# A change to a kernel

A Trainium2 kernel in raw Bass. Each change is traced through the code before it is run; then its result is given, and at the end why.

## The inputs

From the reference program:

~~~python
D_MODEL = 1024
BATCH = 1
SEQ = 128
DEPTH = 1
DEC_BATCH = 1
DEC_SEQ = 512
PAST_LEN = 128
GRID_W = 64
EPS = 1e-6
FOURIER_GROUPS = 8
FOURIER_GROUP_DIM = 128
FOURIER_DIM = FOURIER_GROUPS * FOURIER_GROUP_DIM
D_INNER = 2 * D_MODEL
HEAD_DIM = 64
N_HEADS = D_INNER // HEAD_DIM
N_GROUPS = 4
HEADS_PER_GROUP = N_HEADS // N_GROUPS
D_STATE = 128
GN = N_GROUPS * D_STATE
CONV_DIM = D_INNER + 2 * GN
CONV_W = 5
CHUNK = 128
COL_Z = FOURIER_DIM
COL_XBC = COL_Z + D_INNER
COL_DT = COL_XBC + CONV_DIM
COL_GATE = COL_DT + 2 * N_HEADS
D_IN_PROJ = COL_GATE + 2 * D_MODEL
PEER_HEADS = 8
N_KEYS = 128
N_EXPERTS = N_KEYS * N_KEYS
D_KEY = 256
HALF_KEY = D_KEY // 2
TOPK = 16
TOKEN_BLOCK = 128
kernel_name = 'hybrid_fnet_ssd_peer_diffusion_step'
_drawn_inputs = setup_inputs
def setup_inputs(seed: int = 0) -> dict:
    key = jax.random.key(seed)
    ks = jax.random.split(key, 32)
    f32 = jnp.float32
    nrm = lambda k, shape, s: jax.random.normal(k, shape, f32) * s
    dt0 = jnp.exp(jax.random.uniform(ks[14], (DEPTH, 2, N_HEADS), f32, np.log(1e-3), np.log(1e-1)))
    return {
        'x_prompt': nrm(ks[0], (BATCH, SEQ, D_MODEL), 1.0),
        'x_sample': nrm(ks[1], (DEC_BATCH, DEC_SEQ, D_MODEL), 1.0),
        'state_ssd': nrm(ks[2], (DEC_BATCH, DEPTH, 2, N_HEADS, HEAD_DIM, D_STATE), 0.1),
        'c': nrm(ks[3], (DEC_BATCH, D_MODEL), 1.0),
        'c_ctx': nrm(ks[4], (D_MODEL,), 1.0),
        'w_ada': nrm(ks[5], (DEPTH, D_MODEL, 6 * D_MODEL), 0.3 * D_MODEL ** -0.5),
        'b_ada': nrm(ks[6], (DEPTH, 6 * D_MODEL), 0.02),
        'norm_mix_pre': 1.0 + nrm(ks[7], (DEPTH, D_MODEL), 0.02),
        'norm_mix_post': 1.0 + nrm(ks[8], (DEPTH, D_MODEL), 0.02),
        'norm_ffn_pre': 1.0 + nrm(ks[9], (DEPTH, D_MODEL), 0.02),
        'norm_ffn_post': 1.0 + nrm(ks[10], (DEPTH, D_MODEL), 0.02),
        'w_in': nrm(ks[11], (DEPTH, D_MODEL, D_IN_PROJ), D_MODEL ** -0.5),
        'w_conv': nrm(ks[12], (DEPTH, CONV_W, CONV_DIM), CONV_W ** -0.5),
        'b_conv': nrm(ks[13], (DEPTH, CONV_DIM), 0.02),
        'a_log': jnp.log(jax.random.uniform(ks[15], (DEPTH, 2, N_HEADS), f32, 1.0, 16.0)),
        'dt_bias': dt0 + jnp.log(-jnp.expm1(-dt0)),
        'd_skip': 1.0 + nrm(ks[16], (DEPTH, 2, N_HEADS), 0.1),
        'ssd_norm': 1.0 + nrm(ks[17], (DEPTH, D_INNER), 0.02),
        'w_fourier': nrm(ks[18], (DEPTH, FOURIER_DIM, D_MODEL), FOURIER_DIM ** -0.5),
        'w_ssd_out': nrm(ks[19], (DEPTH, D_INNER, D_MODEL), D_INNER ** -0.5),
        'w_out': nrm(ks[20], (DEPTH, D_MODEL, D_MODEL), D_MODEL ** -0.5),
        'peer_query': nrm(ks[21], (DEPTH, D_MODEL, PEER_HEADS * D_KEY), D_MODEL ** -0.5),
        'peer_sub_keys': nrm(ks[22], (DEPTH, PEER_HEADS, 2, N_KEYS, HALF_KEY), HALF_KEY ** -0.5),
        'peer_u': nrm(ks[23], (DEPTH, N_EXPERTS, D_MODEL), D_MODEL ** -0.5),
        'peer_v': nrm(ks[24], (DEPTH, N_EXPERTS, D_MODEL), D_MODEL ** -0.5),
    }
def setup_inputs(seed=0):
    import zlib
    import numpy as np
    out = dict(_drawn_inputs(seed))
    spreads = {}
    factors = {'state_ssd': 3.555,
     'norm_mix_post': 4.766,
     'norm_ffn_post': 8.0,
     'd_skip': 2.868,
     'ssd_norm': 4.597}
    for name, (base, spread) in spreads.items():
        noise = np.random.default_rng([zlib.crc32(name.encode()), seed]).standard_normal(out[name].shape)
        drawn = base * np.exp(spread * noise) if base else spread * noise
        out[name] = __import__('jax').numpy.asarray(drawn.astype(out[name].dtype))
    for name, factor in factors.items():
        out[name] = (out[name] * factor).astype(out[name].dtype)
    return out
~~~

## The kernel

This version passes the check below. Parts that the changes do not touch are left out, as marked.

~~~python
from contextlib import ExitStack, contextmanager
import numpy as np
import concourse.bass as bass
from concourse import mybir
from concourse.bass import ds
F32 = mybir.dt.float32
BF16 = mybir.dt.bfloat16
U32 = mybir.dt.uint32
I32 = mybir.dt.int32
ACT = mybir.ActivationFunctionType
ALU = mybir.AluOpType
AX = mybir.AxisListType
P = 128
# ... lines 14 to 28 left out
PH, TOPK, NKEY = 8, 16, 128
# ... lines 30 to 44 left out
def product_numbers():
    q, first = 10, {}
    for who, name in TAIL:
        if name[0] != "Q":
            first[who, name] = q
            q += len(TILES[who])
    return first
# ... lines 52 to 54 left out
def gate_numbers():
    n, first = 0, {}
    for who, name in TAIL:
        if name[:2] in ("Z0", "Z1", "Z2", "Z3", "GA", "SO"):
            first[who, name] = n
            n += len(TILES[who])
    return first
# ... lines 62 to 83 left out
CSTEPS = PH * TOPK + LEAD
# ... lines 85 to 88 left out
def gates_before():
    at, done, s = {}, 0, 0
    places = [(name, i) for name in WITH if name[:2] != "WO" for i in range(4)]
    for name, i in places + [(name, i) for i in range(4) for name in ("WO0", "WO1")]:
        at[name, i] = []
        while done >= TOPK * (s + 1):
# ... lines 95 to 99 left out
PICKS = PH * TOPK
# ... lines 101 to 105 left out
    seen, number, before = {}, [], []
# ... lines 107 to 114 left out
ASTEPS = 2 * PICKS + APART_LEAD
CTX_BESIDE = (5, 5, 5, 5, 4, 4, 0, 0)
APART_BESIDE = (0, 0, 0, 0, 0, 4, 8, 8)
APART_TOP_BESIDE = {3: 0, 5: 1, 7: 2}
APART_TOP_AT = {16 * n - 9: n for n in range(3, 2 * PH)}
APART_EARLY = 20
SOFTMAX_AT = 8
UNITS = 32
UNIT = 8
APART_BUILD = [int(u % 8 in (1, 4, 7)) for u in range(UNITS)]
APART_BETWEEN = 104
HALF = NKEY // 2
FIRST_ORDER = list(range(0, 32)) + list(range(56, 64)) + list(range(32, 56))
SECOND_ORDER = list(range(HALF))
NSLOT = 6
BLOCKS = ([("u", i) for i in FIRST_ORDER]
          + [blk for i in SECOND_ORDER for blk in (("v", i), ("u", HALF + i))]
          + [("v", HALF + i) for i in SECOND_ORDER])
B_SLOT = ([n % NSLOT for n in range(HALF)] + [n % NSLOT for n in range(2 * HALF)] + [n % NSLOT for n in range(HALF)])
B_TURN, B_BEFORE = turns(B_SLOT)
B_NUMBER = {blk: n for n, blk in enumerate(BLOCKS)}
U_ORDER = FIRST_ORDER + [HALF + i for i in SECOND_ORDER]
# ... lines 137 to 139 left out
START_1 = sum(APART_BESIDE) + APART_EARLY
START_BETWEEN = START_1 + sum(APART_BUILD)
START_LAST = START_BETWEEN + APART_BETWEEN
def gates_of_apart():
    at = {}
    for n in range(2 * PH):
        step = after_step(n)
        if step < START_1:
            where = ("first", 52 + 2 * n)
        elif step < START_BETWEEN:
            where = ("build", (step - START_1) * UNITS // sum(APART_BUILD))
        elif step < START_LAST:
            where = ("between", (step - START_BETWEEN) * HALF // APART_BETWEEN)
# ... lines 153 to 157 left out
GROUPS, IN_GROUP = 8, 2 * P // 8
CHUNK = 4
MULT_LAG = 20
def mults_at():
    at = {}
    for n in range(HALF):
        at.setdefault(START_BETWEEN + (MULT_LAG + n) * APART_BETWEEN // HALF, []).append(n)
    return at
MULTS_AT = mults_at()
PAIRS = ((6, 7), (0, 1), (2, 3))
NORM_STEP = max(PICKS + APART_LEAD, START_LAST)
NORM_TOPS = PH + min(n for j, n in APART_TOP_AT.items() if j > NORM_STEP)
RESULT_1_AT = NORM_STEP + 8
BESIDE = {2: 3, 5: 4, 8: 5}
THIRDS = (0, 3, 6, KT)
COPY_AT = {u + 1: i for u, i in BESIDE.items()}
# ... lines 174 to 187 left out
    def __call__(self, ins, wait=None):
# ... lines 189 to 196 left out
        start, before = self.n, self.marks
# ... lines 198 to 202 left out
def layer_kernel(nc, a, outs):
    y_out, st_out = outs
    with ExitStack() as ctx:
        def sb(name, shape, dt=F32):
            return ctx.enter_context(nc.sbuf_tensor(name, shape, dt))
        def sem(name):
            return ctx.enter_context(nc.semaphore(name))
        bank = [ctx.enter_context(nc.psum_tensor(f"bank{i}", [P, 512], F32)) for i in range(8)]
        shp = sb("shape_consts", [P, 7, P])
        sel = sb("sel_sb", [P, HEADS])
        ident, tri, ones = shp[:, 0, :], [shp[:, 1, :], shp[:, 2, :]], shp[:, 3, :]
        identb = sb("identb", [P, P], BF16)
        maskb = sb("maskb", [P, 2, P], BF16)
        eps = sb("eps", [P, 1])
        cond = sb("cond_sb", [P, KT, 2])
        adab = sb("adab_sb", [P, 48])
        mod = sb("mod", [P, 48, 2])
        norms = sb("norms_sb", [P, 4, KT])
        scl = sb("scl", [P, 4, KT, 2])
        ssdn = sb("ssdn_sb", [P, 16])
        convw = sb("convw_sb", [P, 24, TAPS])
        convb = sb("convb_sb", [P, 24])
        hrow = sb("hrow", [P, 3, 2 * HEADS])
        dsum = sb("dsum", [P, HEADS])
# ... lines 227 to 232 stand in the diff
            o = int(kb * KB)
            assert o + n <= 200 * KB, (kb, n)
            return arena[:, o:o + n]
# ... lines 236 to 261 left out
        Us = [at(kb, NT * 512).rearrange("p (t c) -> p t c", t=NT) for kb in (92, 119.5)]
# ... lines 263 to 270 left out
        yTl = [at(kb, 4 * LAT).rearrange("p (k t) -> p k t", k=4) for kb in (158, 54, 64, 74)]
# ... lines 272 to 281 left out
        rows = [[at(kb, D) for kb in two] for two in ((92, 84), (96, 88), (106, 158), (131.25, 162))]
        h2Tc = at(102, KT * P).rearrange("p (k t) -> p k t", k=KT)
        h2a = at(178, 2 * D).rearrange("p (t c) -> p t c", t=2)
        h2Tp = [at(kb, KT * 2 * P).rearrange("p (k t) -> p k t", k=KT) for kb in (52, 150)]
# ... lines 286 to 309 left out
        score_a = [at(kb, 2 * P) for kb in (*range(142, 150), *range(158, 162), 127.25, 128.25, 129.25, 130.25)]
        urow = [at(kb, D) for kb in (92, 96, 190, 194, 110, 114)]
        vrow = [at(kb, D) for kb in (166, 170, 174, 186)]
        pv_c, pv_a = at(135.25, D), [at(16, D), at(178, D)]
        tables_c = [at(125.75 + 0.5 * i, PICKS) for i in range(3)]
        tables_a = [at(kb, 2 * PICKS) for kb in (198, 199, 108)]
# ... lines 316 to 323 stand in the diff
        blocks = [at(20 + 4 * i, D) for i in range(NSLOT)]
        Aw = at(44, HALF * 2 * P).rearrange("p (i t) -> p i t", i=HALF)
        def entries(which, n, count=1):
            first = PICKS
            got = tables_c[which][:, n:n + count] if n < first else tables_a[which][:, n - first:n - first + count]
            return got.bitcast(I32) if which == 0 else got
        IDX, DTAB, WTAB = range(3)
# ... lines 331 to 348 stand in the diff
            if name not in S:
                S[name] = sem(name)
            return S[name]
        NAMES = ("consts_in x_in pos_in w_free tm_full tm_free tr_full tr_free cond_ready ada_rows ada_done coef_ready "
# ... lines 353 to 358 left out
                 "vc_used pv_done out_ready out_done ew_done gw_done tw_full tw_out ieq_done ihot_done jhot_done "
                 "g_full g_done gs_staged gm_done s_full s_out av_done dve act waited")
# ... lines 361 to 365 left out
        staged_out = [sem(f"staged_slot{i}_out") for i in range(2)]
        gates_sem = [sem(f"gates_slot{i}_in") for i in range(2)]
        b_in = [sem(f"block_slot{i}_in") for i in range(NSLOT)]
        gates_far = nc.dram_tensor("gates_far", (GROUPS, P, HALF * IN_GROUP), F32).ap()
        block = ctx.enter_context(nc.Block())
        win = a["w_in"].rearrange("(k p) n -> p k n", p=P)
        CONSTS = ["shp", "sel", "cond", "ada_b", "norms", "ssd_norm", "conv_w", "conv_b", "a_log", "dt_bias", "d_skip"]
# ... lines 373 to 377 left out
        def _(sp):
            for nm in ("cst_out",):
                sp.nop().then_inc(s(nm), 16)
            for dst, name in ((shp, "shp"), (sel, "sel"), (cond, "cond"), (adab, "ada_b"), (norms, "norms"), (ssdn, "ssd_norm"),
# ... lines 382 to 385 left out
            def load(n, src, cols, first=False, k=KT, off=0):
                if not first:
# ... lines 388 to 493 left out
            def load_block(n):
                kind, i = BLOCKS[n]
                block_free(n)
                if HALF <= n < HALF + NSLOT and B_SLOT[n] >= 4:
                    sp.wait_ge(s("g_full"), UNITS)
                src = a["peer_ut"][i] if kind == "u" else a["peer_v"][NKEY * i:NKEY * i + NKEY, :]
                sp.dma_start(blocks[B_SLOT[n]], src).then_inc(b_in[B_SLOT[n]], 16)
            far = gates_far.rearrange("g p (i t) -> p g i t", i=HALF)
            def load_gates(c):
                if c >= 2:
                    sp.wait_ge(s("gm_done"), CHUNK * (c - 1))
                sp.dma_start(gates_in[c % 2], far[:, :, CHUNK * c:CHUNK * c + CHUNK, :]).then_inc(gates_sem[c % 2], 16)
            for n in range(HALF):
                load_block(n)
            for q in range(GROUPS):
                sp.wait_ge(s("gs_staged"), 4 * q + 4)
                sp.dma_start(gates_far[q], staged[q % 2].rearrange("p i t -> p (i t)")).then_inc(staged_out[q % 2], 16)
            for q in range(2):
                sp.wait_ge(staged_out[q], 8 * GROUPS)
            chunks = iter(range(HALF // CHUNK))
            for n in range(HALF, len(BLOCKS)):
                load_block(n)
                passed = (n - HALF) // 2 if n < 3 * HALF else HALF + (n - 3 * HALF) // 2
                if n == HALF + NSLOT:
# ... lines 518 to 528 left out
        def _(pe):
            for nm in ("y_full",):
                pe.nop().then_inc(s(nm), 1)
            mm = nc.tensor.matmul
# ... lines 533 to 536 left out
            def ada_rows(n, slot, first=False):
                pe.wait_ge(w_in[slot], (n - slot) * 8 + 16)
                if not first:
                    pe.wait_ge(s("ada_rows"), n - 1)
                w = ring[slot].rearrange("p (k c) -> p k c", k=KT)
                for k in range(KT):
                    last = mm(bank[slot][0:2, :], cond[:, k, :], w[:, k, :], start=(k == 0), stop=(k == KT - 1))
# ... lines 544 to 566 left out
            def xbc_tile(g, i, thirds=(0, 1, 2)):
# ... lines 568 to 576 left out
                for k in ks:
                    mm(bank[2][:, :], w[:, k, c0:c0 + P], hT[:, k, P:TOK], start=(k == 0), stop=(k == KT - 1),
# ... lines 579 to 581 left out
                for k in range(KT):
                    last = mm(bank[3][:, 0:P], w[:, k, c0:c0 + P], hT[:, k, 0:P],
# ... lines 584 to 591 left out
            for t in range(NT):
                for k in range(KT):
                    last = mm(bank[7][:, 64 * t:64 * t + 64], hT[:, k, t * P:(t + 1) * P], wdt[:, k, :],
# ... lines 595 to 599 left out
            for d in range(2):
                mm(b7[:, :, 32 * d:32 * d + 32], tri[d], dA[:, :, 32 * d:32 * d + 32], start=True, stop=True)
            mm(bank[0][:, 0:320], ones, dA.rearrange("p t h -> p (t h)"), start=True, stop=True).then_inc(s("cs_full"), 1)
            pe.wait_ge(s("identb_ready"), 1)
            def fourier_tile(q):
# ... lines 605 to 612 left out
                for k in range(KT):
                    last = mm(bank[2 + q % 2][:, :], hT[:, k, t * P:(t + 1) * P], w[:, k, :],
# ... lines 615 to 619 left out
            def scan_group(g, overlap):
# ... lines 621 to 637 left out
                for k, (d, c) in enumerate(STATES):
# ... lines 639 to 643 left out
                    mm(bank[k % 2][:, :], Btok[:, c, :], xd[:, k, :], start=True, stop=True).then_inc(s("st_full"), 1)
# ... lines 645 to 794 left out
            for q4 in range(4):
                pe.wait_ge(s("ch_free"), 6 * NG + q4 + 1)
                for i in range(4):
                    hi = 4 * q4 + i
                    last = mm(bank[(2, 3, 4, 7)[q4]][:, i * P:(i + 1) * P], qTc[:, hi, :], keys[:, hi, :],
# ... lines 800 to 832 left out
            def out_of_tile(t):
                for j in range(2):
# ... lines 835 to 838 left out
                    for k in range(KT):
                        last = mm(bank[q % 5][:, :], rows_of(k), w[:, k, :], start=(k == 0), stop=(k == KT - 1))
# ... lines 841 to 852 left out
            def queries(half, pair):
# ... lines 854 to 860 left out
                for k in range(KT):
                    last = mm(bank[n % 4][:, 0:2 * P], w[:, k, c0:c0 + P], h2Tp[1 - pair][:, k, :],
                              start=(k == 0), stop=(k == KT - 1))
                last.then_inc(s("fq_full"), 1)
            def scores(h):
                for pair in range(2):
# ... lines 867 to 869 left out
                    for t in range(2):
                        for i in range(2):
                            last = mm(bank[4 + (2 * h + pair) % 4][:, (2 * t + i) * P:(2 * t + i + 1) * P],
# ... lines 873 to 890 left out
            def s_block(i):
# ... lines 892 to 896 left out
                for k in range(KT):
                    last = mm(bank[4 + n % 2][:, 0:2 * P], ut[:, k, :], h2Tp[1][:, k, :], start=(k == 0), stop=(k == KT - 1))
# ... lines 899 to 903 left out
                        last = nc.tensor.transpose(bank[6 + w // 2][:, (2 * w + t) % 4 * P:((2 * w + t) % 4 + 1) * P],
                                                   table[:, t, :], ident)
                last.then_inc(s("tw_full"), 1)
            def build_unit(u):
                pe.wait_ge(s("ihot_done"), u + 1)
                pe.wait_ge(s("jhot_done"), u + 1)
                if u >= 3:
# ... lines 911 to 918 stand in the diff
                pe.wait_ge(b_in[B_SLOT[number]], 16 * B_TURN[number])
                if i >= HALF:
                    pe.wait_ge(s("gm_done"), i - HALF + 1)
                v = blocks[B_SLOT[number]]
                for t in range(2):
                    for half in range(2):
                        last = mm(bank[2 * t + half][:, :], Aw[:, i % HALF, t * P:t * P + P], v[:, 512 * half:512 * half + 512],
# ... lines 926 to 929 left out
                s_block(i)
                if n == 58:
                    turn_tables()
            pe.wait_ge(s("tw_out"), 1)
            for u in range(UNITS):
                build_unit(u)
            pe.wait_ge(s("g_done"), 2 * UNITS)
            pe.wait_ge(s("gs_staged"), UNITS)
            for i in SECOND_ORDER:
                v_block(i)
                s_block(HALF + i)
            for i in SECOND_ORDER:
                v_block(HALF + i)
        @block.scalar
        def _(act):
# ... lines 945 to 949 left out
            def take_ada(n):
                act.wait_ge(s("w_free"), n + 1)
                A(adar[0:2, 512 * n:512 * n + 512], bank[n % 2][0:2, :], ACT.Copy).then_inc(s("ada_rows"), 1)
# ... lines 953 to 972 left out
            def into_cin(g, i):
# ... lines 974 to 976 left out
                A(cin[:, i % 2, 2:130], bank[3][:, 0:P], ACT.Copy)
                A(cin[:, i % 2, 134:646], bank[2][:, :], ACT.Copy).then_inc(s("ch_free"), 1)
            def silu(g, i, first=False):
                act.wait_ge(s("conv_done"), g * 6 + i + 1)
                if i == 0 and not first:
# ... lines 982 to 991 left out
            def take_fourier(q):
# ... lines 993 to 996 left out
                A(Us[j][:, t, :], bank[2 + q % 2][:, :], ACT.Copy).then_inc(s("tm_free"), 1)
            def scan_exps(g, overlap):
# ... lines 999 to 1007 left out
                A(cbT[:, 0:4, :], bank[4][:, :].rearrange("p (t c) -> p t c", t=4), ACT.Copy)
                A(cbT[:, 4, :], bank[7][:, 0:P], ACT.Copy).then_inc(s("cb_done"), 1)
# ... lines 1010 to 1075 left out
            def gates(item):
                act.wait_ge(s("u_used"), (item + 1) * TOPK)
# ... lines 1078 to 1092 left out
            def take_odd(f):
# ... lines 1094 to 1096 left out
                A(odds[f % 2], bank[f % 2][:, EVEN:LAT], ACT.Copy).then_inc(s("d2_act"), 1)
            for f in range(KT):
# ... lines 1099 to 1101 left out
                A(Pq[:, f % 2, 0:LAT], bank[5 + f % 2][:, :], ACT.Copy).then_inc(s("d1_act"), 1)
# ... lines 1103 to 1126 left out
            for i, t in enumerate(LAT4):
                take(Q["l", "FO0"] + i, a_out(t, slice(0, 512)), ACT.Copy)
            for j in range(4):
                act.wait_ge(s("ch_full"), 6 * NG + j + 1)
                A(qTc[:, 4 * j:4 * j + 4, :], bank[j % 2][:, :].rearrange("p (i t) -> p i t", i=4),
                  ACT.Copy).then_inc(s("ch_free"), 1)
            for u in range(4):
                act.wait_ge(s("sc_full"), u + 1)
                A(score_c[:, 512 * u:512 * u + 512], bank[(2, 3, 4, 7)[u]][:, :], ACT.Copy).then_inc(s("sc_free"), 1)
            for i, t in enumerate(LAT4):
                between("l", "FO1", i)
                take(Q["l", "FO1"] + i, a_out(t, slice(512, 1024)), ACT.Copy)
# ... lines 1139 to 1161 left out
            def take_h2(n):
                t = WO_ORDER[n]
                for h in range(2):
                    u = T_HL + 2 * n + h
                    act.wait_ge(s("tr_full"), u + 1)
                    A(h2Tp[t // 2 - (t % 2 == 0)][:, 4 * h:4 * h + 4, (t + 1) % 2 * P:((t + 1) % 2 + 1) * P],
                      bank[5 + u % 2][:, :].rearrange("p (k t) -> p k t", k=4), ACT.Copy).then_inc(s("tr_free"), 1)
# ... lines 1169 to 1182 left out
            def take_queries(half, pairs=(0, 1)):
                for pair in pairs:
# ... lines 1185 to 1188 left out
                    A(qTl[n % 8], bank[n % 4][:, 0:2 * P], ACT.Copy).then_inc(s("fq_out"), 1)
            def take_scores(h):
                act.wait_ge(s("fs_full"), 2 * h + 1)
                A(score_w[:, :, 256 * h:256 * h + 256], bank[4 + (2 * h) % 4][:, :].rearrange("p (t n) -> p t n", t=2),
                  ACT.Copy).then_inc(s("fs_out"), 1)
                act.wait_ge(s("fs_full"), 2 * h + 2)
                for t in range(2):
                    last = A(score_a[PH * t + h], bank[4 + (2 * h + 1) % 4][:, 256 * t:256 * t + 256], ACT.Copy)
                last.then_inc(s("fs_out"), 1)
            def tile_norm(n, src, out):
                ch(A(out, src, ACT.Square, accum_out=pstat[:, n, 0:1]))
                A(pstat[:, n, 1:2], pstat[:, n, 0:1], ACT.Sqrt, bias=eps[:], scale=1.0 / D).then_inc(s("pv_done"), 1)
# ... lines 1201 to 1218 left out
            def take_s(n, i):
                act.wait_ge(s("s_full"), n + 1)
                if i >= HALF:
                    act.wait_ge(s("av_done"), i - HALF + 1)
# ... lines 1223 to 1226 left out
                A(Aw[:, i % HALF, :], bank[4 + n % 2][:, 0:2 * P], ACT.Gelu_apprx_tanh).then_inc(s("s_out"), 1)
            for n, i in enumerate(FIRST_ORDER):
# ... lines 1229 to 1235 left out
                for item in APART_GATES.get(("first", n), []):
                    gates(item)
                if n == 54:
                    store(0, 1)
            act.wait_ge(s("tw_full"), 1)
            A(turned_w[:, 0:2, :], bank[6][:, :].rearrange("p (w t) -> p w t", w=2), ACT.Copy)
            A(turned_w[:, 2, :], bank[7][:, 0:2 * P], ACT.Copy).then_inc(s("tw_out"), 1)
            act.wait_ge(s("tw_out"), 1)
            def take_gates(u):
                if u >= 8 and u % 4 == 0:
                    act.wait_ge(staged_out[u // 4 % 2], 16 * (u // 8))
                for q in range(2):
                    act.wait_ge(s("g_done"), 2 * u + q + 1)
                    t0 = (UNIT * u + 4 * q) % IN_GROUP
# ... lines 1250 to 1257 stand in the diff
                take_s(HALF + n, HALF + i)
                for item in APART_GATES.get(("between", n), []):
                    gates(item)
# ... lines 1261 to 1280 left out
            for t in range(2):
                act.wait_ge(s("pv_done"), 4 + t)
                A(pstat[:, 3 + t, 3:4], pstat[:, 3 + t, 1:2], ACT.Sqrt, bias=eps[:], scale=1.0 / D).then_inc(s("pv_done"), 1)
# ... lines 1284 to 1286 left out
        def _(pool):
            TT = nc.gpsimd.tensor_tensor
            with pool.Fori(0, NG) as g:
# ... lines 1290 to 1292 left out
                for k, (d, c) in enumerate(STATES):
                    if k < 4:
                        wait_alone(pool, s("tr_free"), g * XB_UNITS + T_XB + TURN.index(c) + 1)
                    TT(xd[:, k, :].rearrange("p (r w) -> p r w", r=HG), x8[c],
                       dtd[:, c, ds(g * HG + 32 * d, HG)].unsqueeze(2).broadcast_to([P, HG, HD]),
                       ALU.mult).then_inc(s("xd_ready"), 1)
                def decay_dt(u):
# ... lines 1300 to 1302 left out
                    TT(eb, eb, dt_[:, c, ds(g * HG + 32 + 4 * hq, 4)].unsqueeze(2).broadcast_to([P, 4, P]),
                       ALU.mult).then_inc(s("eb_ready"), 1)
                def x_skip(c):
                    wait_alone(pool, s("y_free"), g * NT + c + 1)
                    TT(xD.rearrange("p (r w) -> p r w", r=HG), x8[c],
                       dsum[:, ds(g * HG, HG)].unsqueeze(2).broadcast_to([P, HG, HD]),
# ... lines 1309 to 1326 left out
            for j in range(CSTEPS):
                if j < PICKS:
                    if j % TOPK == 0:
                        pool.wait_ge(s("topk_done"), j // TOPK + 1)
# ... lines 1331 to 1336 left out
            def rows_of_apart(n):
                for _ in range(n):
                    j = next(asteps, None)
                    if j is None:
                        return
                    if j < 2 * PICKS:
                        if j % TOPK == 0:
                            pool.wait_ge(s("topk_done"), PH + j // TOPK + 1)
                        if j == 32:
                            pool.wait_ge(s("out_done"), 16)
                        u_row(PICKS + j)
# ... lines 1348 to 1370 stand in the diff
                    gate_block(n)
        @block.vector
        def _(dve):
            for nm in ("y_free",):
                dve.nop().then_inc(s(nm), 1)
            V = nc.vector
            TT, TS, STT, CP = V.tensor_tensor, V.tensor_scalar, V.scalar_tensor_tensor, V.tensor_copy
            ch = Chain(dve, s("dve"))
            def rstd(cols, n, std_sem, var_sem, turn=1):
                TS(cols, cols, 1.0 / n, EPS, ALU.mult, ALU.add).then_inc(s(var_sem), 1)
                dve.wait_ge(s(std_sem), turn)
# ... lines 1382 to 1387 stand in the diff
            dve.wait_ge(s("x_in"), 16 * NT)
            dve.wait_ge(s("pos_in"), 64)
            for t in range(1, NT):
# ... lines 1391 to 1398 left out
            ch(TT(mod[:], bank[7][:, 0:96].rearrange("p (m c) -> p m c", c=2),
                  adab[:].unsqueeze(2).broadcast_to([P, 48, 2]), ALU.add))
            for i, (m, n) in enumerate(((SC1, 0), (SC2, 2))):
                STT(scl[:, i], mod[:, m * 8:m * 8 + 8, :], 1.0, norms[:, n, :].unsqueeze(2).broadcast_to([P, KT, 2]),
                    ALU.add, ALU.mult)
            for i, (m, n) in enumerate(((GA1, 1), (GA2, 3))):
                last = TT(scl[:, 2 + i], mod[:, m * 8:m * 8 + 8, :], norms[:, n, :].unsqueeze(2).broadcast_to([P, KT, 2]),
# ... lines 1406 to 1423 left out
            all5 = lambda r: r.unsqueeze(1).broadcast_to([P, NT, 64])
# ... lines 1425 to 1436 left out
            ch(CP(parts[:, :, 0, :], ncs.rearrange("p t (d h) -> p (t d) h", d=2)))
            ch(TT(left, ncs.rearrange("p t (d h) -> p (t d) h", d=2), parts[:, :, 0, :], ALU.subtract))
            ch(CP(parts[:, :, 1, :], left))
            ch(TT(left, left, parts[:, :, 1, :], ALU.subtract))
            ch(CP(parts[:, :, 2, :], left))
# ... lines 1442 to 1461 left out
            def scan_group(g, overlap):
                CP(selg[:], selb[:, ds(g * HG, HG)]).then_inc(s("dAg_ready"), 1)
                for n, t in enumerate(TURN):
                    dve.wait_ge(s("tr_full"), g * XB_UNITS + T_XB + n + 1)
                    CP(xtok[:, t, :], bank[5 + n % 2][:, :]).then_inc(s("tr_free"), 1)
                convolve(g, 5)
                dve.wait_ge(s("tr_full"), g * XB_UNITS + T_XB + 6)
                CP(Btok[:, 0:4, :], bank[6][:, :].rearrange("p (t c) -> p t c", t=4)).then_inc(s("tr_free"), 1)
                dve.wait_ge(s("tr_full"), g * XB_UNITS + T_XB + 7)
                CP(Btok[:, 4, :], bank[5][:, 0:P]).then_inc(s("tr_free"), 1)
# ... lines 1472 to 1474 left out
                per_head = lambda table, c, d: table[:, c, ds(g * HG + 32 * d, HG)].unsqueeze(2).broadcast_to([P, HG, HD])
                dve.wait_ge(s("h0_in"), g * 32 + 32)
                dve.wait_ge(s("tr_free"), g * XB_UNITS + T_XB + 7)
                for k, (d, c) in enumerate(STATES):
# ... lines 1479 to 1485 left out
                    else:
                        dve.wait_ge(s("st_full"), g * 8 + k + 1)
                        CP(cst[:, d, :], bank[k % 2][:, :]).then_inc(s("st_free"), 1)
                    if k == 2 and overlap:
                        convolve(g + 1, 1)
                def chunk_out(c):
# ... lines 1492 to 1500 left out
                    else:
                        ch(CP(yc, xD))
                    TT(yc, yc, bank[5 + c % 2][:, :], ALU.add).then_inc(s("y_free"), 1)
                dve.wait_ge(s("cb_done"), g + 1)
                for u in range(2 * NT):
# ... lines 1506 to 1508 left out
                    ch(TT(ef, ef, dt_[:, c, ds(g * HG + 4 * hq, 4)].unsqueeze(2).broadcast_to([P, 4, P]), ALU.mult))
# ... lines 1510 to 1513 left out
                    TT(Mm[:, u % 2], ef, cbT[:, c, :].unsqueeze(1).broadcast_to([P, 4, P]),
# ... lines 1515 to 1524 left out
            CP(csT[0:96, 0:4].rearrange("p t d l -> p (t d l)"), bank[5][0:96, :].bitcast(BF16))
            CP(csT[0:96, 4].rearrange("p d l -> p (d l)"), bank[6][0:96, :].bitcast(BF16)[:, 0:2 * P]).then_inc(s("csT_ready"), 1)
# ... lines 1527 to 1558 left out
            def take_rows(u, kinds, who):
                for kind in kinds:
                    for h in range(2):
                        dve.wait_ge(s("row_full"), u + 1)
                        CP(rows[kind][who][:, 512 * h:512 * h + 512], bank[6 + h][:, :]).then_inc(s("row_free"), 1)
# ... lines 1564 to 1568 left out
            def rstd_y(first, end, turn):
                dve.wait_ge(s("sq_done"), max(SQ_Y[t, 3] for t in range(first, end)))
                cols = stat[:, 30 + first:30 + end]
                ch(V.tensor_reduce(cols, stat[:, 10 + 4 * first:10 + 4 * end].rearrange("p (t j) -> p t j", j=4), AX.X, ALU.add))
# ... lines 1573 to 1594 left out
            def top(item):
# ... lines 1596 to 1603 left out
                for half in range(2):
                    best16(v16[:, 16 * half:16 * half + 16], i16[:, 16 * half:16 * half + 16],
                           src[:, half, :], sw2[:, half, :])
                CP(i16f, i16)
                ch(TT(cand.rearrange("p (a b) -> p a b", a=TOPK),
                      v16[:, 0:16].unsqueeze(2).broadcast_to([P, 16, 16]),
                      v16[:, 16:32].unsqueeze(1).broadcast_to([P, 16, 16]), ALU.add))
                best16(tv, tp, cand, cand2)
                over = entries(DTAB, item * TOPK, TOPK) if t not in WHOLE else d_w[:, t - 3, TOPK * h:TOPK * h + TOPK]
                TS(over, tv, tv[:, 0:1], None, ALU.subtract)
# ... lines 1614 to 1620 stand in the diff
                      ALU.mult))
                ch(V.tensor_reduce(pick, eq, AX.X, ALU.add))
                if t in WHOLE:
                    for half in range(2):
                        last = CP(ij_w[half][:, t - 3, TOPK * h:TOPK * h + TOPK], pick[:, 16 * half:16 * half + 16])
                    last.then_inc(s("topw_done"), 1)
                else:
                    STT(entries(IDX, item * TOPK, TOPK), pick[:, 0:16], float(NKEY), pick[:, 16:32],
                        ALU.mult, ALU.add).then_inc(s("topk_done"), 1)
            def u_dot(k):
                item, m = divmod(k, TOPK)
# ... lines 1632 to 1634 left out
                V.tensor_tensor_reduce(out=urow[slot], in0=urow[slot], in1=h2c if item < PH else h2a[:, item // PH - 1, :],
                                       scale=1.0, scalar=0.0, op0=ALU.mult, op1=ALU.add, accum_out=to).then_inc(s("u_used"), 1)
            def weights(item):
                dve.wait_ge(s("ge_done"), item + 1)
                if item < PH:
                    ch(V.reciprocal(erec, esum))
                    STT(entries(WTAB, item * TOPK, TOPK), ge, erec, ex, ALU.mult, ALU.mult).then_inc(s("w_done"), 1)
                else:
                    w = entries(WTAB, item * TOPK, TOPK)
                    ch(V.reciprocal(erec, esum_a[:, item - PH:item - PH + 1]))
                    ch(STT(w, w, erec, entries(DTAB, item * TOPK, TOPK), ALU.mult, ALU.mult))
# ... lines 1646 to 1654 left out
            def context_step(j):
                if j < PH * TOPK:
                    u_dot(j)
                if LEAD - 1 <= j < CSTEPS - 1 and j % TOPK == LEAD - 1 - TOPK:
                    weights(j // TOPK - 1)
                    dve.wait_ge(s("w_done"), j // TOPK)
# ... lines 1661 to 1676 left out
            def put_fourier(f):
# ... lines 1678 to 1682 left out
                CP(ft[:, 0:EVEN:EVEN - 1], b[:, 0:EVEN:EVEN - 1])
                CP(FT[:, f, 0:P], bank[2 + f % 2][:, 0:P]).then_inc(s("d2_free"), 1)
            for f in range(KT):
# ... lines 1686 to 1688 left out
                CP(Pq[:, f % 2, LAT:], bank[(7, 4)[f % 2]][:, 0:2 * P]).then_inc(s("d1_dve"), 1)
# ... lines 1690 to 1701 left out
            for h in range(2):
                dve.wait_ge(s("tr_full"), T_MC + h + 1)
                CP(mTc[:, 4 * h:4 * h + 4, :],
# ... lines 1705 to 1708 left out
            for h in range(2):
                dve.wait_ge(s("tr_full"), T_HC + h + 1)
                CP(h2Tc[:, 4 * h:4 * h + 4, :],
# ... lines 1712 to 1742 left out
            for u in range(8):
                t, h = divmod(u, 2)
                dve.wait_ge(s("tr_full"), T_ML + u + 1)
                CP(mTl[:, 4 * h:4 * h + 4, t * P:(t + 1) * P],
# ... lines 1747 to 1758 left out
            def apart_steps(n):
                for _ in range(n):
# ... lines 1761 to 1765 left out
                    if j >= APART_LEAD:
                        if j % TOPK == APART_LEAD % TOPK:
                            weights(PH + (j - APART_LEAD) // TOPK)
# ... lines 1769 to 1780 left out
            def weigh_whole():
                dve.wait_ge(s("ew_done"), 1)
                by_head = d_w.rearrange("p t (h k) -> p (t h) k", h=PH)
                ch(V.tensor_reduce(sums_w, by_head, AX.X, ALU.add))
# ... lines 1785 to 1796 stand in the diff
                dve.wait_ge(s("g_full"), u + 1)
                if u == 0:
                    dve.wait_ge(s("s_out"), HALF)
                for q in range(2):
                    part = Aw[:, :, UNIT * u + 4 * q:UNIT * u + 4 * q + 4]
# ... lines 1802 to 1814 stand in the diff
                top(4 * PH + h)
                context_steps(CTX_BESIDE[h])
                if h in APART_TOP_BESIDE:
# ... lines 1818 to 1823 left out
            dve.wait_ge(s("tw_out"), 1)
# ... lines 1825 to 1827 left out
            for t in WHOLE:
# ... lines 1829 to 1831 left out
                for half in range(2):
                    part = slice(512 * half, 512 * half + 512)
                    ch(STT(pv_a[0][:, part], bank[2 * (t - 3) + half][:, :], pstat[:, n, 2:3], row(3, 1)[:, part],
                           ALU.mult, ALU.mult))
                TT(x1(t), pv_a[0], x1(t), ALU.add).then_inc(s("out_ready"), 1)
def shape_constants():
    f = np.float32
    i = np.arange(P)
    shp = np.zeros((P, 7, P), f)
    shp[:, 0] = np.eye(P)
    shp[:, 1] = i[:, None] <= i[None, :]
    shp[:, 2] = i[:, None] >= i[None, :]
    shp[:, 3] = 1
    shp[:, 6] = i[None, :]
    sel = np.where((i[:, None] < 96) & (i[:, None] % HEADS == np.arange(HEADS)[None, :]), -1.0, 0.0).astype(f)
    shp[:, 4] = np.where(i[:, None] <= i[None, :], 0, NEG)
    shp[:, 5] = np.where(i[:, None] >= i[None, :], 0, NEG)
# ... lines 1849 to 1857 left out
    return {"shp": shp, "sel": sel, "chm": chm.astype(f), "posm": (np.concatenate([np.cos(angl)[:, :EVEN], np.sin(angl)[:, 1:EVEN - 1]], 1) / np.sqrt(LAT)).astype(f),
# ... lines 1859 to 1895 left out
~~~

## The check

Each version is built for the chip and then run in the instruction-level simulator with its race detector on. The run must end, and the outputs must be finite and agree with the reference within bounds. A version can fail by a data race, a semaphore race, a deadlock, NaN or inf, wrong values, a read of memory that it has not written, or a refusal by the build. The simulator fills memory that was never written with NaN and refuses most reads of bytes that still belong to an earlier tile. The race detector takes semaphore waits and drains, with what follows from them, as order. Queue order serves between TensorE's matmuls and transposes, except in the row-tile case below; on another engine it does not order a compute instruction's write after an earlier compute instruction's read, whatever the distance. It also counts as data races, when nothing orders them, two engines on one PSUM bank and 32-partition quadrant, reads included; two matmuls from different row tiles of one tiling mode into one bank and quadrant; and two Pool instructions in which different Q7 cores both read or both write the same 16 partitions, the cores being counted from each operand's start partition. A wait on an engine's compute instruction covers its earlier compute instructions. Most reads of SBUF or PSUM bytes last written under another tensor's name are refused, padding included.

## Change 1, to the kernel above

~~~diff
--- before.py
+++ after.py
@@ -227,6 +227,7 @@
         selb = sb("selb", [P, HEADS], BF16)
         selg = sb("selg", [P, HG], BF16)
         stat = sb("stat", [P, 64])
+        iota16 = sb("iota16", [P, TOPK], BF16)
         KB = 256
         arena = sb("arena", [P, 200 * KB])
         def at(kb, n):
@@ -316,8 +317,8 @@
         ij_w = [at(kb, 2 * PICKS).rearrange("p (t n) -> p t n", t=2) for kb in (109, 139.25)]
         d_w = at(140.25, 2 * PICKS).rearrange("p (t n) -> p t n", t=2)
         turned_w = at(131.25, 3 * 2 * P).rearrange("p (w t) -> p w t", w=3)
-        hot_i = [at(kb, UNIT * P).rearrange("p (t i) -> p t i", t=UNIT) for kb in (134.25, 118)]
-        hot_j = [at(36 + 4 * i, UNIT * P).rearrange("p (t j) -> p t j", t=UNIT) for i in range(2)]
+        hot_i = [at(kb, UNIT * P).rearrange("p (t i) -> p t i", t=UNIT) for kb in (134.25, 118, 92)]
+        hot_j = [at(kb, UNIT * P).rearrange("p (t j) -> p t j", t=UNIT) for kb in (36, 40, 96)]
         staged = [at(20 + 8 * i, HALF * IN_GROUP).rearrange("p (i t) -> p i t", i=HALF) for i in range(2)]
         gates_in = [at(131.25 + 4 * i, GROUPS * CHUNK * IN_GROUP).rearrange("p (g i t) -> p g i t", g=GROUPS, i=CHUNK)
                     for i in range(2)]
@@ -331,18 +332,17 @@
         scratch = at(118, 6 * KB)
         sw, sw2 = (at(118 + i, 256).rearrange("p (h n) -> p h n", h=2) for i in range(2))
         cand, cand2 = at(120, 256), at(121, 256)
-        eq = at(122, 512).rearrange("p (k n) -> p k n", n=TOPK)
+        eq = at(122, 256).bitcast(BF16).rearrange("p (k n) -> p k n", n=TOPK)
         small = at(124, 12 * 32).rearrange("p (i n) -> p i n", i=12)
         v16, pick = small[:, 0], small[:, 1]
-        i16, i16f = small[:, 2].bitcast(U32), small[:, 3]
+        i16, i16f = small[:, 2].bitcast(U32), small[:, 3, 0:TOPK].bitcast(BF16)
         tv, tp = small[:, 4, 0:TOPK], small[:, 4, TOPK:].bitcast(U32)
-        tij, tijf = small[:, 5].bitcast(U32), small[:, 6]
+        tij, tijf = small[:, 5].bitcast(U32), small[:, 6, 0:TOPK].bitcast(BF16)
         dots = [small[:, 7, 0:TOPK], small[:, 11, 0:TOPK]]
         ge, ex = small[:, 7, TOPK:], small[:, 8, 0:TOPK]
         esum, erec = small[:, 9, 0:1], small[:, 9, 1:2]
         pstat = small[:, 10].rearrange("p (w i) -> p w i", w=8)
         esum_a, sums_w = small[:, 11, TOPK:], small[:, 8, TOPK:]
-        iota16 = shp[:, 6, 0:TOPK]
         iota = shp[:, 6, :]
         S = {}
         def s(name):
@@ -911,8 +911,8 @@
                     pe.wait_ge(s("g_done"), 2 * (u - 2))
                     pe.wait_ge(s("gs_staged"), u - 2)
                 for t in range(UNIT):
-                    last = mm(bank[PAIRS[u % 3][t // 4]][:, P * (t % 4):P * (t % 4) + P], hot_j[u % 2][:, t, :],
-                              hot_i[u % 2][:, t, :], start=True, stop=True)
+                    last = mm(bank[PAIRS[u % 3][t // 4]][:, P * (t % 4):P * (t % 4) + P], hot_j[u % 3][:, t, :],
+                              hot_i[u % 3][:, t, :], start=True, stop=True)
                 last.then_inc(s("g_full"), 1)
             def v_block(i):
                 number = B_NUMBER["v", i]
@@ -1250,8 +1250,18 @@
                     last = A(staged[u // 4 % 2][:, :, t0:t0 + 4],
                              bank[PAIRS[u % 3][q]][:, :].rearrange("p (t i) -> p i t", t=4)[:, HALF:, :], ACT.Copy)
                 last.then_inc(s("gs_staged"), 1)
+            def weigh_i(u):
+                act.wait_ge(s("ieq_done"), u + 1)
+                for t in range(UNIT):
+                    one = hot_i[u % 3][:, t, :]
+                    last = A(one, one, ACT.Copy, scale=turned_w[:, 2, UNIT * u + t:UNIT * u + t + 1])
+                last.then_inc(s("ihot_done"), 1)
+            for u in range(3):
+                weigh_i(u)
             for u in range(UNITS):
                 take_gates(u)
+                if u + 3 < UNITS:
+                    weigh_i(u + 3)
                 for item in APART_GATES.get(("build", u), []):
                     gates(item)
             for n, i in enumerate(SECOND_ORDER):
@@ -1348,23 +1358,12 @@
                     if j >= APART_LEAD:
                         v_row(PICKS + j - APART_LEAD)
             rows_of_apart(START_1)
-            pool.wait_ge(s("tw_out"), 1)
-            def weigh_i(u):
-                pool.wait_ge(s("ieq_done"), u + 1)
-                TT(hot_i[u % 2], hot_i[u % 2],
-                   turned_w[:, 2, UNIT * u:UNIT * u + UNIT].unsqueeze(2).broadcast_to([P, UNIT, P]),
-                   ALU.mult).then_inc(s("ihot_done"), 1)
             def gate_block(n):
                 pool.wait_ge(s("s_out"), HALF + n + 1)
                 pool.wait_ge(gates_sem[n // CHUNK % 2], 16 * (n // CHUNK // 2 + 1))
                 part = Aw[:, n, :].rearrange("p (g t) -> p g t", g=GROUPS)
                 TT(part, part, gates_in[n // CHUNK % 2][:, :, n % CHUNK, :], ALU.mult).then_inc(s("gm_done"), 1)
-            weigh_i(0)
-            weigh_i(1)
-            for u in range(UNITS):
-                rows_of_apart(APART_BUILD[u])
-                if u + 2 < UNITS:
-                    weigh_i(u + 2)
+            rows_of_apart(START_BETWEEN - START_1)
             for j in range(START_BETWEEN, ASTEPS):
                 rows_of_apart(1)
                 for n in MULTS_AT.get(j, []):
@@ -1382,6 +1381,7 @@
             dve.wait_ge(s("consts_in"), 16 * len(CONSTS))
             CP(identb[:], ident)
             CP(selb[:], sel[:])
+            CP(iota16[:], shp[:, 6, 0:TOPK])
             V.memset(eps[:], EPS)
             CP(maskb[:], shp[:, 4:6, :]).then_inc(s("identb_ready"), 1)
             TT(dsum[:], hrow[:, 2, 0:HEADS], hrow[:, 2, HEADS:], ALU.add)
@@ -1614,7 +1614,7 @@
                 TS(tij[:, 0:16], tp, 4, None, ALU.logical_shift_right)
                 ch(TS(tij[:, 16:32], tp, 15, None, ALU.bitwise_and))
                 ch(CP(tijf, tij))
-                ch(TT(eq, iota16.unsqueeze(1).broadcast_to([P, 32, 16]), tijf.unsqueeze(2).broadcast_to([P, 32, 16]),
+                ch(TT(eq, iota16[:].unsqueeze(1).broadcast_to([P, 32, 16]), tijf.unsqueeze(2).broadcast_to([P, 32, 16]),
                       ALU.is_equal))
                 e4 = eq.rearrange("p (h k) n -> p h k n", h=2)
                 ch(TT(e4, e4, i16f.rearrange("p (h n) -> p h n", h=2).unsqueeze(2).broadcast_to([P, 2, 16, 16]),
@@ -1785,12 +1785,12 @@
                 ch(V.reciprocal(sums_w, sums_w))
                 TT(by_head, by_head, sums_w.unsqueeze(2).broadcast_to([P, 2 * PH, TOPK]), ALU.mult).then_inc(s("gw_done"), 1)
             def equal(u):
-                if u >= 2:
-                    dve.wait_ge(s("g_full"), u - 1)
+                if u >= 3:
+                    dve.wait_ge(s("g_full"), u - 2)
                 for w, hot, done in ((0, hot_i, "ieq_done"), (1, hot_j, "jhot_done")):
                     if w and u < 2:
                         dve.wait_ge(s("s_full"), HALF)
-                    TT(hot[u % 2], iota.unsqueeze(1).broadcast_to([P, UNIT, P]),
+                    TT(hot[u % 3], iota.unsqueeze(1).broadcast_to([P, UNIT, P]),
                        turned_w[:, w, UNIT * u:UNIT * u + UNIT].unsqueeze(2).broadcast_to([P, UNIT, P]),
                        ALU.is_equal).then_inc(s(done), 1)
             def gate_unit(u):
@@ -1802,13 +1802,13 @@
                     TT(part, part, bank[PAIRS[u % 3][q]][:, :].rearrange("p (t i) -> p i t", t=4)[:, 0:HALF, :],
                        ALU.mult).then_inc(s("g_done"), 1)
             def build():
-                equal(0)
-                equal(1)
+                for u in range(3):
+                    equal(u)
                 for u in range(UNITS):
                     apart_steps(APART_BUILD[u])
                     gate_unit(u)
-                    if u + 2 < UNITS:
-                        equal(u + 2)
+                    if u + 3 < UNITS:
+                        equal(u + 3)
             context_steps(4)
             for h in range(PH):
                 top(3 * PH + h)
~~~

### Trace

1. The hunks, in order.
 - Setup: `iota16` becomes its own BF16 tensor [P, 16].
 - `hot_i` has slots at KiB 134.25, 118 and 92; `hot_j` at 36, 40 and 96. Each slot is 1024 floats, or 4 KiB.
 - `eq`, `i16f` and `tijf` become BF16 views. The `iota16` view of `shp` goes.
 - PE `build_unit` indexes the hot tables by `u % 3`.
 - ScalarE gains `weigh_i`: three calls first, then unit u+3 after each `take_gates(u)`.
 - Pool loses its `tw_out` wait, `weigh_i` and its waits on `ieq_done`. The 12 build rows become one call.
 - DVE fills `iota16` before `maskb`.
 - `top` uses `iota16[:]`. `equal` waits for `g_full >= u-2` from u = 3. `build` runs three units ahead.

2. Space outside the arena, in bytes per partition: shp 3584, sel 128, identb 256, maskb 512, eps 4, cond 64, adab 192, mod 384, norms 128, scl 256, ssdn 64, convw 480, convb 96, hrow 768, dsum 128, selb 64, selg 16, stat 256. The sum is 7380. With the arena's 204800 that is 212180, and with `iota16`'s 32 bytes it is 212212. The limit is about 208 KiB, or about 212,800. Rounding eps, selg and other small tensors up adds under 100 bytes. It fits.

3. `iota16`: who writes it before the first read? `CP(iota16[:], shp[:, 6, 0:TOPK])` stands after the `consts_in` wait. It is followed on the same engine by many chained instructions (`ch`). A wait on a later DVE instruction covers this one, and `top` comes much later. The write and the reads use the same name. This closes.

4. BF16 views and exactness. `eq` is `at(122, 256)`, 1 KiB, which holds 512 BF16 elements, as 32 × 16 needs. `small[:, 3, 0:TOPK].bitcast(BF16)` gives 32 elements, matching `i16` and its `CP(i16f, i16)`; `tijf` is the same. `iota16` and `tij` hold 0..15 and `i16` holds 0..127, all exact in BF16, whose significand has 8 bits. The comparison gives 0 or 1, and the product is an exact index or 0. `tensor_reduce` writes `pick`, which stays FP32, with one nonzero term per row. `pick[:, 0:16] * 128 + pick[:, 16:32]` therefore keeps every bit. These operands are in SBUF, so the rule on narrow PSUM writes does not arise. No value changes.

5. Slot reuse of the hot tables. `equal(u)` for u = 0, 1, 2 fills slots 0, 1, 2 without a `g_full` wait. `equal(3)` rewrites slot 0 after `g_full >= 1`, so PE has finished unit 0. For u = 17, slot 2, the wait is 15, so units 0..14 are done, and the slot's last reader was unit 14. For u = 31, slot 1, the wait is 29, which covers unit 28. Are ScalarE's reads and writes of the slot covered too? PE's unit u-3 waited for `ihot_done >= u-2`, raised by the last of its eight activations, and a wait on that covers the earlier seven. The chain activation → `ihot_done` → matmul → `g_full` → `equal` closes both the write-after-read and the write-after-write.

6. ScalarE's new instructions. `A(one, one, ACT.Copy, scale=turned_w[:, 2, k:k+1])` reads and writes a [P, 128] SBUF slice in place, with a [P, 1] scale. The Trainium skill's ScalarE page allows scale as a per-partition pointer. The helper `A` is in omitted lines. `turned_w` is written on ScalarE and `act.wait_ge(s("tw_out"), 1)` stands before, so the read of the scale is not left to queue order. `ieq_done` is incremented only by `equal`, so u+1 means unit u. The result is the old product, token by token.

7. Can the move to ScalarE make a cycle?
 - Start: DVE issues `equal(0..2)`, whose `hot_j` part waits for `s_full >= 32+32` when u < 2; PE signals that before `build_unit`. ScalarE weighs 0, 1 and 2, PE builds 0, DVE runs `gate_unit(0)`, ScalarE runs `take_gates(0)`.
 - Trip u: `take_gates(u)` waits for `g_done >= 2u+2`. `weigh_i(u+3)` then needs `equal(u+3)`, which DVE issues right after `gate_unit(u)` and which needs only `g_full >= u+1`. That count was already reached.
 - `gates(item)` comes after `weigh_i(u+3)`. If item 2 follows step 47, it falls at (47-44)·32//12 = 8. The ones of `APART_BUILD` are at 1, 4, 7, 9, so DVE meets step 47 at unit 9, before `gate_unit(9)`. Units up to 11 are weighed by then, so DVE is not held by ScalarE's table work.
 - End: u = 28 weighs unit 31, and trips 29..31 weigh nothing. The 32 increments match.
 PE's waits on `g_done` and `gs_staged` are unchanged. No cycle is found in the printed lines.

8. Pool without its waits. `START_BETWEEN - START_1` is 12, equal to `sum(APART_BUILD)`, so the step count is kept. Rows can now be gathered before `tw_out`. Their slot guards are inside `u_row` and `v_row`, which are omitted. `gate_block` keeps its waits for `s_out` and `gates_sem`. The staged gates pass through `gs_staged` 32, which ScalarE raises after `weigh_i(31)`. `gates_in` covers 131.25 to 139.25, over `turned_w` and `hot_i[0]`. Their last ScalarE and PE uses precede `gs_staged` 32, and the printed `staged_out` waits follow it. That overlap closes.

9. The SP queue still waits for `g_full >= UNITS` before it refills block slots 4 and 5 (36 and 40). The guard `if w and u < 2` covers the first use of those two. `hot_j[2]` at 96 is not a block slot, so leaving it out for u = 2 is right.

10. Is the memory at 92..100 free during the build? `urow = [at(kb, D) for kb in (92, 96, 190, 194, 110, 114)]` puts row slots 0 and 1 exactly there. Build rows are 44..55, and Pool may prefetch beyond them. If these rows take slots 0 or 1, the gather and `u_dot` collide with `equal(2)` and later units. The slot assignment is in omitted lines. `if j == 32: pool.wait_ge(s("out_done"), 16)` hints at a new region from row 32 on, without naming it. If slots 0 and 1 serve only context rows, ScalarE's gates for those items wait for `u_used` before `tw_out`, which DVE awaits. That would also order DVE's in-place writes before `equal(2)`. The place stays open, and nothing printed shows a collision.

11. `hot_i[1]` at 118..122 lies over `sw`, `sw2`, `cand` and `cand2`. A `top` keyed at step 55 would fall at unit 31, when slot 1 is live. Both indexings put unit 31 there (31 % 2 = 1 and 31 % 3 = 1). The lines of `apart_steps` that decide this are omitted. The new indexing does not move the live unit at that point, so no added exposure is shown.

12. Weighing. Values, space, counts and the table handshake close. The riskiest access is `equal(2)` writing `hot_i[2]` and `hot_j[2]` over `urow` slots 0 and 1. For context rows the `tw_out` wait would close it, while rows gathered into them during the build would give a data race. For the slots themselves, reuse is closed by `dve.wait_ge(s("g_full"), u - 2)`. With no printed line showing a fault, the forecast is a pass, with a data race as the main alternative.

Verdict before the run: it passes the check (chance of passing: 71 in 100).

### Result

The version failed with a data race.

~~~text
RaceCondition: Single-core race (core 0)
READ(arena) without proper synchronization with prior op WRITE(arena) which is DVE instruction #1978, but this READ is only synchronized with DVE instructions through #1975.
Prior Instruction I-15989 : DVE TensorTensor out=[dt.float32@arena_set+23552:[[51200, 128], [1, 1024]]] in=[dt.float32@shape_consts_set+768:[[896, 128], [0, 8], [1, 128]], dt.float32@arena_set+33616:[[51200, 128], [1, 8], [0, 128]]] op=AluOpType.is_equal  update:S[ieq_done]++1
Current Instruction I-15993 : DVE TensorTensor wait:S[s_out]>=64 out=[dt.float32@arena_set+11264:[[51200, 128], [256, 64], [1, 4]]] in=[dt.float32@arena_set+11264:[[51200, 128], [256, 64], [1, 4]], dt.float32@bank6_set:[[512, 128], [1, 64], [128, 4]]] op=AluOpType.mult  update:S[g_done]++1
~~~

## Trying a fix

The prior write starts at arena float 23552, which is 92 KiB: `hot_i[2]`. Its input at 33616 is `turned_w` (33600) plus 16, so it is `equal(2)`. The current instruction starts at 11264, 44 KiB, and reads bank 6: `gate_unit(0)`. `Aw` holds 64 rows of 256 floats, 44 to 108 KiB, so rows 48 to 55 are 92 to 100. The slot at 92, and equally `hot_j[2]` at 96, overwrite live activations. Step 10 doubted this place but looked at `urow`. A wait would order the accesses yet leave wrong values, so both slots must move to memory dead during the build. KiB 142 to 146 holds `score_a[0:4]`, likely spent by step 39. KiB 122 to 124 was `eq`, since change 1 only its first half; 139.25 to 141.25 was `ij_w[1]` and `d_w`, spent once `tw_out` rises. These two pieces form `hot_j[2]`.

~~~diff
--- before.py
+++ after.py
@@ -318,6 +318,8 @@
         d_w = at(140.25, 2 * PICKS).rearrange("p (t n) -> p t n", t=2)
         turned_w = at(131.25, 3 * 2 * P).rearrange("p (w t) -> p w t", w=3)
-        hot_i = [at(kb, UNIT * P).rearrange("p (t i) -> p t i", t=UNIT) for kb in (134.25, 118, 92)]
-        hot_j = [at(kb, UNIT * P).rearrange("p (t j) -> p t j", t=UNIT) for kb in (36, 40, 96)]
+        hot_i = [[at(kb, 4 * P).rearrange("p (t i) -> p t i", t=4) for kb in two]
+                 for two in ((134.25, 136.25), (118, 120), (142, 144))]
+        hot_j = [[at(kb, 4 * P).rearrange("p (t j) -> p t j", t=4) for kb in two]
+                 for two in ((36, 38), (40, 42), (122, 139.25))]
         staged = [at(20 + 8 * i, HALF * IN_GROUP).rearrange("p (i t) -> p i t", i=HALF) for i in range(2)]
         gates_in = [at(131.25 + 4 * i, GROUPS * CHUNK * IN_GROUP).rearrange("p (g i t) -> p g i t", g=GROUPS, i=CHUNK)
@@ -912,6 +914,6 @@
                     pe.wait_ge(s("gs_staged"), u - 2)
                 for t in range(UNIT):
-                    last = mm(bank[PAIRS[u % 3][t // 4]][:, P * (t % 4):P * (t % 4) + P], hot_j[u % 3][:, t, :],
-                              hot_i[u % 3][:, t, :], start=True, stop=True)
+                    last = mm(bank[PAIRS[u % 3][t // 4]][:, P * (t % 4):P * (t % 4) + P], hot_j[u % 3][t // 4][:, t % 4, :],
+                              hot_i[u % 3][t // 4][:, t % 4, :], start=True, stop=True)
                 last.then_inc(s("g_full"), 1)
             def v_block(i):
@@ -1254,5 +1256,5 @@
                 act.wait_ge(s("ieq_done"), u + 1)
                 for t in range(UNIT):
-                    one = hot_i[u % 3][:, t, :]
+                    one = hot_i[u % 3][t // 4][:, t % 4, :]
                     last = A(one, one, ACT.Copy, scale=turned_w[:, 2, UNIT * u + t:UNIT * u + t + 1])
                 last.then_inc(s("ihot_done"), 1)
@@ -1791,7 +1793,10 @@
                     if w and u < 2:
                         dve.wait_ge(s("s_full"), HALF)
-                    TT(hot[u % 3], iota.unsqueeze(1).broadcast_to([P, UNIT, P]),
-                       turned_w[:, w, UNIT * u:UNIT * u + UNIT].unsqueeze(2).broadcast_to([P, UNIT, P]),
-                       ALU.is_equal).then_inc(s(done), 1)
+                    for q in range(2):
+                        t0 = UNIT * u + 4 * q
+                        last = TT(hot[u % 3][q], iota.unsqueeze(1).broadcast_to([P, 4, P]),
+                                  turned_w[:, w, t0:t0 + 4].unsqueeze(2).broadcast_to([P, 4, P]),
+                                  ALU.is_equal)
+                    last.then_inc(s(done), 1)
             def gate_unit(u):
                 dve.wait_ge(s("g_full"), u + 1)
~~~

No hot table then lies inside `Aw`, and the arena keeps its size. Each `equal` writes two halves per table and raises its semaphore on the second, which covers the first, so the counts stay. The four-token halves match the indexing on PE and ScalarE. The risk is in omitted lines: a top inside the build would overwrite 122, or a later reader may need 142 to 146. START_1 is 40 and the nearest top steps are 39 and 55, outside build steps 40 to 51. Chance of passing: 77 in 100.

The patched version passed the check.

The pass confirms that third slots outside `Aw` remove the race with correct values. It cures the fault: the wait counts are unchanged, and no order is added or run-ahead given up. In exchange, each `equal` issues four DVE instructions instead of two. That `score_a[0:4]` is spent by step 39, and `ij_w[1]` and `d_w` once `tw_out` rises, rests in part on left-out lines, and the pass does not prove each new place alone. The patched version was not run on a chip.

## Why change 1 failed

The rule that decides the case is that a rotating slot may only use bytes that hold nothing live while that slot is in use. It follows from the arena's layout: `at(kb, n)` only slices `arena`, and its assertion checks the arena's end, not overlap with other slices. Before the change, the two slots per table lay at 134.25, 118, 36 and 40, all outside `Aw`, so `equal` never touched the activations.

A chip would be harmed (not run): the overwrite destroys live data in any order. The Trainium skill's page "VectorE: DVE Perf Modes" also says the Vector engine's DRAIN does not make a same-engine read-after-write safe.

The trace in hindsight. Step 10 reached the right bytes but asked only about `urow`, although the end of `Aw` was computable from the printed `Aw = at(44, HALF * 2 * P)`. Its sentence that nothing printed shows a collision was therefore false. Step 12 repeated this by naming `urow` as the risk and forecasting a pass. Its claims that values close and that no printed line shows a fault were false too. Step 9 was true that 96 is not a block slot and needs no `s_full` wait as one, but it did not see that `hot_j[2]` lies on `Aw` blocks 52..55. Step 5 proved slot reuse among the hot tables only.

Other numbers were wrong. `sum(APART_BESIDE)` is 20, so `START_1` is 40 and `START_BETWEEN` is 52. Build steps are 40..51, not 44..55. Step 7's placement would be (47-40)·32//12 = 18, and DVE meets step 47 at unit 20. Units through 21 are weighed by then, so its conclusion about that item survives. Step 11 put step 55 in the build, but it falls after it. The run of the patched version showed no second fault.

To carry over. When a rotating buffer gains a slot at a fixed arena address, compute the start and end of every array in that arena that is live while the buffer rotates, here `Aw`, and compare the new slot with each, not only with buffers that share its start address.
